# A change to a kernel

A Trainium2 kernel in raw Bass. Each change is traced through the code before it is run; then its result is given, and at the end why.

## The inputs

From the reference program:

~~~python
D_MODEL = 1024
BATCH = 1
SEQ = 512
DEPTH = 2
DEC_BATCH = 8
DEC_SEQ = 4
PAST_LEN = 1024
PAGE_SIZE = 128
HA_HEADS = 4
HA_DK = 128
HA_DV = 128
HB_HEADS = 8
HB_DIM = 64
HC_HEADS = 4
HC_DK = 128
HC_DV = 128
CONV_W = 4
PEER_HEADS = 8
PEER_TOPK = 16
N_KEYS = 128
N_EXPERTS = N_KEYS * N_KEYS
PEER_QDIM = 256
LIN_CHUNK = 64
Q_BLOCK = 128
PEER_BLOCK = 128
EPS = 1e-6
A_W = HA_HEADS * HA_DK
A_V = HA_HEADS * HA_DV
B_W = HB_HEADS * HB_DIM
C_K = HC_HEADS * HC_DK
C_V = HC_HEADS * HC_DV
CONV_CH = 2 * C_K + C_V
IN_WIDTH = 2 * A_W + 2 * A_V + 3 * B_W + HB_HEADS + 2 * C_K + 2 * C_V + 2 * HC_HEADS + 3 * D_MODEL
kernel_name = "hybrid_hgrn2_fox_gdn_peer_adaln_step"
~~~

The reference program's inputs, by name, type and shape:

~~~text
x_prompt: float32 [1, 512, 1024]
x_sample: float32 [8, 4, 1024]
c_prompt: float32 [1, 1024]
c_sample: float32 [8, 1024]
cache_fox_k: float32 [2, 80, 128, 8, 64]
cache_fox_v: float32 [2, 80, 128, 8, 64]
cache_fox_logf: float32 [2, 80, 128, 8]
page_table: int32 [8, 8]
state_hgrn: float32 [2, 8, 4, 128, 128]
state_gdn: float32 [2, 8, 4, 128, 128]
state_gdn_conv: float32 [2, 8, 3, 1536]
w_ada: float32 [2, 1024, 6144]
b_ada: float32 [2, 6144]
norm_mix: float32 [2, 1024]
norm_ffn: float32 [2, 1024]
w_in: float32 [2, 1024, 8720]
hgrn_lb_logits: float32 [2, 512]
hgrn_norm: float32 [2, 128]
fox_b_f: float32 [2, 8]
fox_q_norm: float32 [2, 64]
fox_k_norm: float32 [2, 64]
gdn_conv_w: float32 [2, 4, 1536]
gdn_a_log: float32 [2, 4]
gdn_dt_bias: float32 [2, 4]
gdn_norm: float32 [2, 128]
w_br_a: float32 [2, 512, 1024]
w_br_b: float32 [2, 512, 1024]
w_br_c: float32 [2, 512, 1024]
w_out: float32 [2, 1024, 1024]
peer_w_q: float32 [2, 1024, 2048]
peer_keys: float32 [2, 2, 128, 128]
peer_u: float32 [2, 16384, 1024]
peer_v: float32 [2, 16384, 1024]
~~~

## The kernel

This version passes the check below. Parts that the changes do not touch are left out, as marked.

~~~python
import itertools
import numpy as np
import concourse.bass as bass
from concourse import mybir
ALU = mybir.AluOpType
ACT = mybir.ActivationFunctionType
F32 = mybir.dt.float32
U32 = mybir.dt.uint32
I32 = mybir.dt.int32
AX = mybir.AxisListType
P = 128
DM = 1024
DC = DM // P
# ... lines 14 to 16 left out
T = TP + TSA
HT = T // 2
NT = TP // P
H = 4
# ... lines 21 to 24 left out
NK = 128
# ... lines 26 to 32 left out
RING = 4
G_ADA, G_Z, G_GT, G_LM, G_BR, G_OUT, G_Q = 4, 11, 6, 8, 4, 2, 4
# ... lines 35 to 38 left out
B_Q = B_OUT + G_OUT
G_W = B_Q + G_Q
G_U, G_V = 32, 32
# ... lines 42 to 54 left out
    for t_, (kind, n) in enumerate(LATE):
# ... lines 56 to 61 left out
LATE_HALVES = [(m, s) for m, s in enumerate(LATE_STEPS) if s and s[4] == 0]
# ... lines 63 to 72 left out
def gate_tile(n):
    return (W_GT * RING) + n // 3 * 5 + (0, 2, 3)[n % 3]
def branch_tile(n):
    return (W_GT * RING) + n // 2 * 5 + (1, 4)[n % 2]
# ... lines 77 to 89 left out
    _o += _w
NPR = _o
C_CN = NSLOT * T
C_W = C_CN + NCN
NTILE = 13
C_SQ = C_W + NTILE * 512
# ... lines 96 to 102 stand in the diff
BLOCKS = (0, 2, 3, 1, 4)
PCOL = (TD, TD + P, 0, P, TG)
GCOL = {0: 0, 1: P, 4: 2 * P, 2: 288, 3: 288 + P}
C_SC = 36 * T
C_IN2 = 89 * TG
C_SVI = 106 * TG
C_CD = C_SVI + 2176
C_TK = C_CD + 2048
N_U1, N_U2, N_U3 = 54, 54, 20
U_FIRST, U_AT_OUT = 18, N_U1 + 24
U_OPEN = -(-N_U3 // RING) * RING + RING
assert N_U1 % 3 == N_U2 % 3 == 0 and N_U1 + N_U2 + N_U3 == NK and C_SC + 3 * DM <= C_IN2 and C_IN2 + 3 * DM <= C_SVI
assert C_IX + TG <= NAR and C_TK + 11 * P <= C_UO and C_UO + 3 * DM <= NK * TD
def row_order():
# ... lines 117 to 131 stand in the diff
LAST_DOT = {b: max(RANK[n] for n in V_ROWS if ROWS[n][0] == "u" and ROWS[n][1] == b) for b in (0, 1)}
def shape_constants():
    s, t = np.arange(P)[:, None], np.arange(P)[None, :]
    x = s ^ t
    c = np.zeros((P, NCN), np.float32)
    def put(name, a):
# ... lines 138 to 160 left out
    rows = np.arange(64)[:, None, None]
# ... lines 162 to 170 left out
def build(nc, a, o):
    sb = lambda name, shape, dt=F32: nc.alloc_sbuf_tensor(name, shape, dt)
    AR = sb("arena", [P, NAR])
    xT = sb("xT", [P, DC, T])
    hflat = sb("hT", [P, DC * T])
    hT = hflat[:, :].rearrange("p (c t) -> p c t", c=DC)
    hD = hflat[:, 0:DC * TD].rearrange("p (c t) -> p c t", c=DC)
    hG = hflat[:, DC * TD:DC * T].rearrange("p (c t) -> p c t", c=DC)
    ring = sb("ring", [P, RING, DC, P])
    ident = sb("ident", [P, P])
    ones = sb("ones", [P, P])
    iota = sb("iota", [P, P])
# ... lines 183 to 188 left out
    epsc = sb("epsc", [P, 3])
    rs8 = sb("rs8", [P, 2, HB])
    PS = nc.alloc_psum_tensor("PS", [P, 8, 512], F32)
# ... lines 192 to 201 left out
    KBETA, QE = Is, GAs
# ... lines 203 to 206 left out
    MT = AR[0:9, 0:6 * DM]
# ... lines 208 to 210 left out
    pair = lambda b: PS[:, b:b + 2, 0:HT]
    WB = AR[:, 0:NK * TD].rearrange("p (i t) -> p i t", t=TD)
    WBt = AR[:, 0:NK * TD].rearrange("p (i t) -> p t i", t=TD)
    ROf = RO[:, :, :].rearrange("p j t -> p (j t)")
    ROd = ROf[:, 0:3 * TD].rearrange("p (j t) -> p j t", j=3)
    GW = ROf[:, 3 * TD:3 * TD + 544]
# ... lines 217 to 227 stand in the diff
    vlaid = vrows.rearrange("(g r j) (d n) -> g d j r n", r=8, j=NK, n=P)
    urows = nc.dram_tensor("u_rows", [NK * NK, DM], F32, kind="Internal").ap()
    ulaid = urows.rearrange("(i e f) (a n) -> i a f e n", e=4, f=32, n=2 * P)
    TABLE = {"u": urows, "v": vrows}
    u_tile = lambda m: m + N_U3 if m < N_U1 + N_U2 else m - N_U1 - N_U2
    def u_in(m):
        o_ = (36 * T if m < N_U1 else C_IN2) + DM * (m % 3)
        return AR[:, o_:o_ + DM]
    def u_out(m):
        o_ = ((C_W + 5 * 512, C_W + 7 * 512, 44 * T) if m < N_U1 else (C_UO, C_UO + DM, C_UO + 2 * DM))[m % 3]
        return AR[:, o_:o_ + DM]
# ... lines 239 to 242 left out
    GST = [SQ[2][:, 0:HT], SQ[2][:, HT:T]]
    GIN = [ZALL[:, 20 + b, :] for b in range(6)]
    HST = [wide(2 * b, 1024).rearrange("p (a n) -> p a n", a=2) for b in range(2)]
    GST2 = [KBETA[:, 2 * b:2 * b + 2, 0:512] for b in range(2)]
    state = lambda st, q: st[:, q // 4, (q % 4) * P:(q % 4 + 1) * P]
    HTK = {0: PS[:, 0:2, :], 1: PS[:, 4:6, :]}
# ... lines 249 to 256 stand in the diff
    RC = sb("RC", [P, 4])
    rtmp = sb("rtmp", [P, 34])
    SM = rtmp
    CO = RO[:, 2, 0:324].rearrange("p (n t) -> p n t", n=12)
    iota16 = iota[:, 0:16]
    BF = [hflat[:, TP * h:TP * (h + 1)] for h in range(HB)]
# ... lines 263 to 266 left out
    class Sig:
        def __init__(self, name, n, first=0):
            self.sem, self.n, self.first, self.name = nc.alloc_semaphore(name), n, first, name
        def at(self, l, k):
            return l * self.n + (k + self.first)
    sem = nc.alloc_semaphore
    ring_full = [sem(f"ring_full{s}") for s in range(RING)]
    ring_used = [sem(f"ring_used{s}") for s in range(RING)]
# ... lines 275 to 323 left out
    sc_mm, sc_s, sc_us = Sig("key_scores_mm", 9), Sig("key_scores_ready", 9), Sig("key_scores_used", 9)
    tk_v, sx_e, rt_v = Sig("best_centred", 1), Sig("best_exp", 1), Sig("routes_ready", 1)
    vn_ld = Sig("v_rows_laid", 16 * NK)
    ul_ld = [Sig(f"u_tile_loaded{b}", 16 * (N_U1 + N_U2) // 3) for b in range(3)]
    ut_v = Sig("u_tile_turned", NK)
    us_st = [Sig(f"u_tile_stored{b}", 64 * len(range(b, NK, 3))) for b in range(3)]
# ... lines 330 to 340 stand in the diff
    PTAB = RO[0:1, 2, 448:512].bitcast(I32)
    LG = AR[:, 6 * T:6 * T + 1056]
    k_pages = lambda q: AR[:, 12 * T + (q % 2) * 4096:12 * T + (q % 2 + 1) * 4096].rearrange("p (c s) -> p c s", c=4)
    QBD = AR[:, 4 * T:4 * T + 1024].rearrange("p (q c m) -> p q c m", q=NSEQ, c=4)
    seq_probs = lambda q: wide(7 + 3 * (q % 2), 1056)
    PTS = [W[0][:, 0:288], W[1][:, 0:288]]
# ... lines 347 to 350 left out
    def v_page(q, pg):
        if q % 2:
            return hflat[:, pg * 512:(pg + 1) * 512]
        o_ = (28 if pg < 4 else 44) * T + pg % 4 * 512
        return AR[:, o_:o_ + 512]
    def tiles_in(l, k):
        return (l * G_ALL + k + 1) * 16
    def tiles_used(l, k):
        return l * G_ALL + k + 1
# ... lines 360 to 362 left out
    def _(sp):
        with sp.Fori(0, L) as l:
            with sp.Fori(0, B_Z) as k:
                for s in range(RING):
                    sp.wait_ge(ring_used[s], l * G_ALL + k)
                    sp.dma_start(ring[:, s, :, :], a["wst"][(l * G_W + k) * RING + s]).then_inc(ring_full[s], 16)
            for n in range(G_Z * RING):
                k, s = B_Z + n // RING, n % RING
                sp.wait_ge(ring_used[s], l * G_ALL + k)
                sp.dma_start(ring[:, s, :, :], a["wst"][(l * G_W + W_Z + Z_ORDER[n // RING]) * RING + s]).then_inc(ring_full[s], 16)
            def gate_store(t_, hf):
# ... lines 374 to 376 left out
                sp.dma_start(gate_rows[LATE[t_][1]][:, hf * HT:(hf + 1) * HT], GST[hf]).then_inc(gt_st[hf].sem, 16)
            def branch_load(n):
                sp.wait_ge(ring_used[n % 4], l * G_ALL + B_BR + n // 4)
                sp.dma_start(ring[:, n % 4, :, :], a["wst"][l * (G_W * RING) + branch_tile(n)]).then_inc(ring_full[n % 4], 16)
            for t_ in range(NLZ, len(LATE) + 4):
                for m in range(NK * (t_ - NLZ) // (len(LATE) + 4 - NLZ), NK * (t_ - NLZ + 1) // (len(LATE) + 4 - NLZ)):
                    g8, d = m // DC, m % DC
                    sp.dma_start(vlaid[g8, d], a["uv"][l * 256 + (NK + d * 16 + g8)]).then_inc(vn_ld.sem, 16)
# ... lines 385 to 387 left out
                if t_ < len(LATE):
                    kind, n = LATE[t_]
                    sp.wait_ge(ring_used[t_ % 4], l * G_ALL + B_LT + t_ // 4)
                    sp.dma_start(ring[:, t_ % 4, :, :], a["wst"][l * (G_W * RING) + (gate_tile(n) if kind == "g" else G_ADA * RING + n)]).then_inc(ring_full[t_ % 4], 16)
# ... lines 392 to 423 left out
            with sp.Fori(B_OUT, G_W) as k:
                for s in range(RING):
                    sp.wait_ge(ring_used[s], l * G_ALL + k)
                    sp.dma_start(ring[:, s, :, :], a["wst"][(l * G_W + k) * RING + s]).then_inc(ring_full[s], 16)
            for n in range(U_OPEN):
                sp.wait_ge(ring_used[n % RING], l * G_ALL + (n // RING + G_W))
                sp.nop(nofuse=True)
                if RING <= n < N_U3 + RING:
                    sp.wait_ge(ut_v.sem, ut_v.at(l, N_U1 + N_U2 + n - RING + 1))
                    sp.nop(nofuse=True)
                sp.dma_start(ring[:, n % RING, :, :], a["uv"][l * 256 + n]).then_inc(ring_full[n % RING], 16)
            with sp.Fori(U_OPEN // RING, G_U + G_V) as k:
                for s in range(RING):
                    sp.wait_ge(ring_used[s], l * G_ALL + (k + G_W))
                    sp.dma_start(ring[:, s, :, :], a["uv"][(l * (G_U + G_V) + k) * RING + s]).then_inc(ring_full[s], 16)
    @block.gpsimd
    def _(g):
        for dst, src in ((xT[:, :, :], a["x"]), (ident[:, :], a["id"]), (ones[:, :], a["ones"]), (iota[:, :], a["iota"]),
                         (cT[:, :, :], a["c"]), (LB[:, :, :], a["lb"])):
            g.dma_start(dst, src).then_inc(init_ld, 16)
        half = lambda ap: ap.rearrange("p (a n) -> p a n", a=2)
        def seq_states_first(l, src, bufs):
            for h in range(2):
                g.dma_start(bufs[h], half(src[l, h])).then_inc(ss_ld[h].sem, 16)
        def seq_states(l, src, dst, base, bufs):
            for h in range(2, H):
# ... lines 450 to 454 left out
                g.dma_start(bufs[h % 2], half(src[l, h])).then_inc(ss_ld[h % 2].sem, 16)
# ... lines 456 to 466 left out
        def u_tiles(l, m0, m1):
            for b in range(3):
                u_load(l, u_tile(m0) + b, m0 + b)
            with g.Fori(0, (m1 - m0) // 3 - 1) as k:
                for b in range(3):
                    g.wait_ge(ut_v.sem, l * NK + k * 3 + (m0 + b + 1))
# ... lines 473 to 478 left out
        with g.Fori(0, L) as l:
# ... lines 480 to 537 left out
            g.dma_start(xkept, xflat).then_inc(xk_st.sem, 16)
            for m in range(N_U1 + N_U2, NK):
# ... lines 540 to 545 left out
            g.wait_ge(vn_ld.sem, vn_ld.at(l, 16 * NK))
# ... lines 547 to 549 left out
            g.wait_ge(xk_st.sem, xk_st.at(l, 16))
            g.nop(nofuse=True)
            for n, (table, blk, k) in enumerate(ROWS):
                if table == "u" and k == 0:
                    g.wait_ge(ix_r.sem, ix_r.at(l, blk + 1))
                    g.nop(nofuse=True)
                if n >= NBUF:
                    used = row_t if on_tensor(n - NBUF) else row_v
                    g.wait_ge(used.sem, used.at(l, RANK[n - NBUF]))
                    g.nop(nofuse=True)
                if n == N_SW + 2:
                    g.wait_ge(ring_used[RING - 1], tiles_used(l, G_W + G_U + G_V - 4))
                    g.nop(nofuse=True)
                if n == N_SW + NBUF:
                    g.dma_start(xflat, xkept).then_inc(xr_ld.sem, 16)
                g.indirect_dma_start(row_buf(n), None, TABLE[table],
                                     bass.IndirectOffsetOnAxis(ap=IDX[:, GCOL[blk] + k:GCOL[blk] + k + 1], axis=0)).then_inc(row_ld[n % NBUF].sem, 16)
        g.wait_ge(y_v.sem, y_v.at(L - 1, 1))
        g.nop(nofuse=True)
        g.dma_start(o["x"], xT[:, :, :]).then_inc(out_st.sem, 16)
# ... lines 570 to 572 left out
    def _(pe):
        mm = nc.tensor.matmul
        tr = nc.tensor.transpose
        def spread(row):
            return ident[:, row:row + 1].to_broadcast([P, P])
        def chunk_mm(dst, w, src):
            for hf in range(2):
                for c in range(DC):
                    i = mm(dst[:, hf, :], w[:, c, :], src[:, c, hf * HT:(hf + 1) * HT], start=(c == 0), stop=(c == DC - 1))
            return i
        def norm_mm(l, n, src):
            for c in range(DC):
# ... lines 585 to 587 left out
                for hf in range(2):
                    i = mm(PS[:, 4 + hf, 0:HT], ones[:, :], src[:, c, hf * HT:(hf + 1) * HT], start=(c == 0), stop=(c == DC - 1))
# ... lines 590 to 616 left out
        with pe.Fori(0, L) as l:
            pe.wait_ge(y_v.sem, y_v.at(l, 0))
            pe.nop(nofuse=True)
            def ada(k):
                for b in range(2):
                    pe.wait_ge(ad_s.sem, ad_s.at(l, k * 2 + (b - 1)))
                    for s in (2 * b, 2 * b + 1):
                        pe.wait_ge(ring_full[s], tiles_in(l, k))
                    for c in range(DC):
                        for j in range(2):
                            i = mm(PS[32 * j:32 * j + 9, b, 0:P], cT[:, c, :], ring[:, 2 * b + j, c, :], start=(c == 0), stop=(c == DC - 1))
                            if c == DC - 1:
                                i.then_inc(ring_used[2 * b + j], 1)
# ... lines 630 to 642 left out
            def late_upto(m1):
                nonlocal late_done, late_half
                for step in LATE_STEPS[late_done:m1]:
                    if step is None:
                        continue
                    kind, t_, n, hf, c = step
                    if c == 0:
                        if hf == 0 and kind != "turn":
                            pe.wait_ge(ring_full[t_ % 4], tiles_in(l, B_LT + t_ // 4))
# ... lines 652 to 662 left out
                    if kind == "m":
# ... lines 664 to 666 left out
                        i.then_inc(ring_used[t_ % 4], 1)
# ... lines 668 to 674 left out
                    else:
                        i = mm(PS[:, bank, 0:HT], ring[:, t_ % 4, c, :], hT[:, c, hf * HT:(hf + 1) * HT], start=(c == 0), stop=(c == DC - 1))
                        if c == DC - 1:
                            i.then_inc(ring_used[t_ % 4] if hf else lt_mm.sem, 1)
# ... lines 679 to 689 left out
            def z_tile(k, s):
                pe.wait_ge(ring_full[s], tiles_in(l, k + B_Z))
                pe.wait_ge(z_ev.sem, z_ev.at(l, k * 4 + (s - 1)))
                chunk_mm(pair(2 * (s % 2)), ring[:, s, :, :], hT).then_inc(ring_used[s], 1)
# ... lines 694 to 778 left out
            for j in range(8):
                h, row, src = (j % 4, 12, 1) if j < 4 else (j % 4, 8, 4)
# ... lines 781 to 951 left out
            def fox_scores(t):
# ... lines 953 to 962 left out
                for e in range(2):
                    mm(PS[:, FS[t % 2][e], i * P:N], ident[:, :], cn("neg"), start=False, stop=True, skip_group_check=True).then_inc(fs_mm.sem, 1)
# ... lines 965 to 1065 left out
            with pe.Fori(0, 2) as kc:
                for c4 in range(4):
                    for st in range(3):
# ... lines 1069 to 1071 left out
                        if st != 1:
                            pe.wait_ge(ring_full[ys % 4], tiles_in(l, kc * 2 + (B_BR + ys // 4)))
                        src = (Qs, QBs, VCs)[st]
# ... lines 1075 to 1078 left out
                        i.then_inc(ring_used[ys % 4] if st else mg_mm.sem, 1)
            pe.wait_ge(mg_v.sem, mg_v.at(l, 24))
            pe.nop(nofuse=True)
            with pe.Fori(0, 2) as k:
                for s in range(RING):
                    pe.wait_ge(ring_full[s], tiles_in(l, k + B_OUT))
                    pe.wait_ge(wo_v.sem, wo_v.at(l, k * 4 + (s - 1)))
                    chunk_mm(pair(2 * (s % 2)), ring[:, s, :, :], MG).then_inc(ring_used[s], 1)
            norm_mm(l, 1, XSQ)
            def query_tile(k, s, first=False):
                pe.wait_ge(ring_full[s], tiles_in(l, k + B_Q))
# ... lines 1090 to 1100 left out
                i.then_inc(ring_used[s], 1)
            keys = pr("keys").rearrange("p (a n) -> p a n", a=2)
            def head_scores(h):
# ... lines 1104 to 1108 left out
                for n, p in enumerate(BLOCKS[:4]):
# ... lines 1110 to 1113 left out
            for j in range(16):
                query_tile(j // RING, j % RING, j == 0)
# ... lines 1116 to 1120 left out
            for j in range(16):
                i = mm(PS[32 * (j // 4):32 * (j // 4) + 32, 4, (j % 4) * P:(j % 4 + 1) * P], QP[:, j, TG:TD], keys[:, j % 2, :], start=True, stop=True)
# ... lines 1123 to 1125 left out
            def token_major(blk, src, c):
                for hf in range(2):
                    dst = HTK[blk][:, hf, :].rearrange("p (a c b) -> p a c b", a=2, c=DC)[:, :, c, :]
                    i = mm(dst, src, ident[:, 64 * hf:64 * hf + 64].rearrange("p (a b) -> p a b", a=2), start=True, stop=True)
                return i
            for c in range(DC):
# ... lines 1132 to 1156 stand in the diff
                pe.nop(nofuse=True)
                if g >= 2:
# ... lines 1159 to 1175 stand in the diff
                for k in range(4):
                    for s in range(RING):
                        pe.wait_ge(ring_full[s], tiles_in(l, (d * 2 + b) * 4 + k + (G_W + G_U)))
                        for j in range(8):
                            row = (k * 4 + s) * 8 + j
                            i = mm(PS[:, 2 + b, 0:TD], ring[:, s, j, :], WB[:, row, :], start=(row == 0), stop=(row == NK - 1))
                        i.then_inc(ring_used[s], 1)
            def turned(n, blk):
                pe.wait_ge(ya_s.sem, ya_s.at(l, n + 1))
                pe.nop(nofuse=True)
                for c in range(DC):
                    i = tr(HTK[blk][:, c // 4, (c % 4) * P:(c % 4 + 1) * P], YT[blk][:, c * P:(c + 1) * P], ident[:, :])
                i.then_inc(yt_mm.sem, 1)
            with pe.Fori(0, 2) as d:
# ... lines 1190 to 1197 left out
    NV = nc.vector
    @block.vector
    def _(v):
        tt, ts, stt, cp = NV.tensor_tensor, NV.tensor_scalar, NV.scalar_tensor_tensor, NV.tensor_copy
        bc = lambda ap, shape: ap.to_broadcast(shape)
# ... lines 1203 to 1230 left out
        for g_ in (att_cp, mg_v, wo_v, y_v, yd_v):
            v.drain().then_inc(g_.sem, g_.first)
        def modulated(h, sh, sc, c):
            ts(h, h, MOD[:, sc + c, 0:1], MOD[:, sh + c, 0:1], ALU.mult, ALU.add).then_inc(h_r.sem, 1)
# ... lines 1235 to 1293 left out
        with v.Fori(0, L) as l:
            def turn_u(m, k=0):
                n = m - N_U1 - N_U2
                if n < 0:
                    v.wait_ge(ul_ld[m % 3].sem, k * 16 + ul_ld[m % 3].at(l, 16 * (m // 3 + 1)))
                    src = u_in(m).rearrange("p (c e f) -> p e c f", c=DC, e=4)
                else:
                    v.wait_ge(ring_full[n % RING], tiles_in(l, G_W + n // RING))
                    src = ring[:, n % RING, :, :].rearrange("p c (e f) -> p e c f", e=4)
# ... lines 1303 to 1306 left out
                NV.transpose(u_out(m).rearrange("p (e c b) -> p e c b", e=4, c=DC), src).then_inc(ut_v.sem, 1)
# ... lines 1308 to 1337 left out
            for lv in range(8):
                for p in range(5 if lv < 3 else 4):
# ... lines 1340 to 1343 left out
                    src = PS[0:w, 4 + n % 4, 0:4 * w].rearrange("p (h t) -> p h t", h=H)
# ... lines 1345 to 1427 left out
            def seq_blocks(dst, src):
                tt(dst.rearrange("p (q n) -> p q n", q=NSEQ), bc(src.unsqueeze(1), [P, NSEQ, P]),
                   bc(cn("sm").unsqueeze(2), [P, NSEQ, P]), ALU.mult).then_inc(bd_r.sem, 1)
# ... lines 1431 to 1482 left out
            for j in range(8):
# ... lines 1484 to 1487 left out
                src, dst = (KCs, KBETA) if j < 4 else (QCs, QE)
# ... lines 1489 to 1598 left out
            def fox_scale(i):
# ... lines 1600 to 1606 left out
                tt(W[10].rearrange("p (h d) -> p h d", h=HB), PS[:, 4 + i % 2, :].rearrange("p (h d) -> p h d", h=HB),
                   bc(rs8[:, i % 2, :].unsqueeze(2), [P, HB, 64]), ALU.mult).then_inc(fn_r.sem, 1)
# ... lines 1609 to 1626 left out
            for c in range(4):
                rows = slice(32 * c, 32 * c + 32)
# ... lines 1629 to 1690 left out
            with v.Fori(0, 2) as kc:
                for c4 in range(4):
                    if c4 < 3:
                        turn_u(N_U1 + c4, kc)
                    for st in range(3):
# ... lines 1696 to 1702 left out
                        else:
                            v.wait_ge(ring_used[ys % 4], tiles_used(l, kc * 2 + (B_BR + ys // 4)))
# ... lines 1705 to 1713 left out
            with v.Fori(0, 2) as k:
                for s in range(RING):
                    v.wait_ge(ring_used[s], tiles_used(l, k + B_OUT))
# ... lines 1717 to 1723 left out
            order = {0: 0, 1: 1}
            at, turned = 0, N_U1 + N_U2
            def row():
                nonlocal at
                n = V_ROWS[at]
                at += 1
                table, blk, k = ROWS[n]
                buf, one = row_buf(n), DOT[:, GCOL[blk] + k:GCOL[blk] + k + 1]
                if table == "v" and k == 0:
                    cols = slice(GCOL[blk], GCOL[blk] + P)
                    v.wait_ge(dot_s.sem, dot_s.at(l, order[blk] + 1))
                    v.nop(nofuse=True)
                    tt(DOT[:, cols], DOT[:, cols], GW[:, cols], ALU.mult)
                    v.drain()
                v.wait_ge(row_ld[n % NBUF].sem, row_ld[n % NBUF].at(l, 16 * (n // NBUF + 1)))
                v.nop(nofuse=True)
                if table == "u":
                    i = NV.tensor_tensor_reduce(buf, buf, htk(blk), 1.0, 0.0, ALU.mult, ALU.add, one)
# ... lines 1742 to 1749 stand in the diff
                    i = stt(htk(blk), buf, one, htk(blk), ALU.mult, ALU.add)
                i.then_inc(row_v.sem, 1)
            def rows(n1):
                while at < n1:
                    row()
            def between(known):
                nonlocal turned
                if turned < NK:
                    turn_u(turned)
                    turned += 1
                elif at < known:
                    row()
            def top16(src, val, idx, hook):
                def best(lo):
                    for j, (x, y) in enumerate(zip(src, val)):
# ... lines 1765 to 1768 left out
                def places(lo):
                    for j, (x, y, z) in enumerate(zip(src, val, idx)):
# ... lines 1771 to 1775 left out
                for j, (x, y) in enumerate(zip(src, val)):
# ... lines 1777 to 1801 left out
            def topk(n, p, known):
# ... lines 1803 to 1829 left out
                for which, pos in ((0, AF), (1, BF)):
                    e2 = AR[:, C_CD:C_CD + 256 * nh].rearrange("p (n a) -> p n a", a=16)
                    e3 = AR[:, C_CD:C_CD + 256 * nh].rearrange("p (h k a) -> p h k a", h=nh, k=16)
                    tt(e2, bc(pos.unsqueeze(2), [P, m, 16]), bc(iota16.unsqueeze(1), [P, m, 16]), ALU.is_equal)
                    between(known)
                    between(known)
                    v.drain()
                    tt(e3, e3, bc(si[:, :, which, :].unsqueeze(2), [P, nh, 16, 16]), ALU.mult)
                    between(known)
                    between(known)
                    v.drain()
                    NV.tensor_reduce(IJ[which], e2, AX.X, ALU.add)
                    between(known)
                    between(known)
                    v.drain()
                if p in order:
                    stt(IJ[0], IJ[0], 128.0, IJ[1], ALU.mult, ALU.add)
                    v.drain()
                    cp(IDX[:, GCOL[p]:GCOL[p] + m], IJ[0])
                    v.drain().then_inc(ix_r.sem, 1)
            for h in range(8):
                head_best(h)
# ... lines 1852 to 1862 stand in the diff
            NV.tensor_reduce(SM[:, :], g3, AX.X, ALU.add)
            v.drain()
            NV.reciprocal(SM[:, :], SM[:, :])
            v.drain()
            tt(g3, g3, bc(SM[:, :].unsqueeze(2), [P, 34, 16]), ALU.mult)
            v.drain()
# ... lines 1869 to 1898 stand in the diff
                v.nop(nofuse=True)
# ... lines 1900 to 1906 stand in the diff
                v.wait_ge(yd_v.sem, yd_v.at(l, c + 1))
# ... lines 1908 to 1914 stand in the diff
            v.wait_ge(ring_used[RING - 1], tiles_used(l, G_W + G_U + G_V - 1))
            v.nop(nofuse=True)
            residual(DC - 1, 40 + DC - 1, (TG, TD), PS[:, 3, 0:TD])
            v.drain().then_inc(yd_v.sem, 1)
            gathered_out(1)
            v.drain().then_inc(y_v.sem, 1)
    @block.scalar
    def _(s_):
        act = nc.scalar.activation
        copy = lambda out, in_: act(out, in_, ACT.Copy)
# ... lines 1925 to 1928 left out
        for g_ in (z_ev, ad_s, qj_s, gl_s):
            s_.drain().then_inc(g_.sem, g_.first)
        def rms(l, n):
            s_.wait_ge(ms_mm.sem, ms_mm.at(l, n + 1))
            act(halves(SQ[3 * n]), pair(4), ACT.Sqrt, bias=epsc[:, 0:1], scale=1.0 / DM).then_inc(rt_r.sem, 1)
        def headnorm(l, g, bias):
            base, R = HN_BASE[g], HN_ROWS[g]
            for n, (slot, _, _, _, _) in enumerate(HN[g]):
# ... lines 1937 to 1940 left out
            act(halves(SQ[3][0:R, :]), PS[0:R, 4:6, 0:HT], ACT.Sqrt, bias=bias[0:R, :], scale=HN_SCALE[g]).then_inc(hn_rt.sem, 1)
        with s_.Fori(0, L) as l:
            s_.wait_ge(y_v.sem, y_v.at(l, 0))
            act(XSQ, xT[:, :, :], ACT.Square).then_inc(sq_r.sem, 1)
            def ada_row(k, b):
                s_.wait_ge(ring_used[2 * b + 1], tiles_used(l, k))
                copy(MT[:, bass.ds((k * 2 + b) * 256, P)], PS[0:9, b, 0:P])
                copy(MT[:, bass.ds((k * 2 + b) * 256 + P, P)], PS[32:41, b, 0:P]).then_inc(ad_s.sem, 1)
# ... lines 1949 to 1956 left out
            copy(halves(ZS), PS[0:16, 6:8, 0:HT]).then_inc(zs_r.sem, 1)
            for n in range(4):
                s_.wait_ge(ring_used[n], tiles_used(l, B_Z))
                act(halves(Fs[:, n, :]), pair(2 * (n % 2)), ACT.Sigmoid)
                act(halves(Ks[:, n, :]), pair(2 * (n % 2)), ACT.Sigmoid, scale=-1.0).then_inc(z_ev.sem, 1)
            for k in range(4, NZ):
                g = Z_ORDER[k // 4]
                s_.wait_ge(ring_used[k % 4], tiles_used(l, B_Z + k // 4))
                act(halves(ZALL[:, 4 * (g + 1) + k % 4, :]), pair(2 * (k % 2)), ACT.Silu if g < 4 else ACT.Copy).then_inc(z_ev.sem, 1)
# ... lines 1966 to 1972 left out
            def late_taken(m1):
                nonlocal late_done, late_first
                while late_done < len(LATE_HALVES) and late_half_end(late_done) <= m1:
                    kind, t_, n, hf, _ = LATE_HALVES[late_done][1]
                    bank = 2 + late_done % 2
                    if kind == "g" and n:
                        s_.wait_ge(gt_st[hf].sem, gt_st[hf].at(l, 16 * n))
# ... lines 1980 to 1982 left out
                    else:
                        s_.wait_ge(ring_used[t_ % 4], tiles_used(l, B_LT + t_ // 4))
                    if kind == "z":
                        copy(ZALL[:, S_QB + n, hf * HT:(hf + 1) * HT], PS[:, bank, 0:HT]).then_inc(z_ev.sem, 1)
                    elif kind == "g":
                        copy(GST[hf], PS[:, bank, 0:HT]).then_inc(lh_s.sem, 1)
                    elif kind == "m":
                        copy(MST[n % 12], PS[:, bank, 0:P]).then_inc(lh_s.sem, 1)
                    else:
                        copy(MODL[:, 8 * n:8 * n + 8, :].rearrange("p m q -> p (m q)"), PS[:, bank, 0:72]).then_inc(lh_s.sem, 1)
# ... lines 1993 to 1996 left out
            for p in range(5):
# ... lines 1998 to 2002 left out
                copy(W[7 + p % 2][0:w, :], PS[0:w, 1, :]).then_inc(hv_cp.sem, 1)
# ... lines 2004 to 2023 left out
            for p in range(5):
# ... lines 2025 to 2030 left out
                for m, dst, b in ((3, 5, 7), (4, 7, 4), (5, 5, 6), (6, 6, 1), (8, 10, 0)):
                    late_taken(late_at("gdn", p * 18 + m - 1))
                    s_.wait_ge(g_mm.sem, g_mm.at(l, M0 + m))
                    copy(Wn(dst), bk(b)).then_inc(g_s.sem, 1)
                late_taken(late_at("gdn", p * 18 + 15))
                s_.wait_ge(g_mm.sem, g_mm.at(l, M0 + 16))
                copy(W[1][:, 0:n4], PS[:, 4, 0:n4]).then_inc(g_s.sem, 1)
                late_taken(late_at("gdn", p * 18 + 16))
                if p < NT:
                    s_.wait_ge(g_mm.sem, g_mm.at(l, M0 + 17))
                    copy(W[11][:, :], PS[:, 5, :]).then_inc(g_s.sem, 1)
                    late_taken(late_at("gdn", p * 18 + 18))
                else:
                    for h in range(H):
                        s_.wait_ge(gu_mm.sem, gu_mm.at(l, h + 1))
                        copy(W[11][0:32, h * P:(h + 1) * P], PS[0:32, 5, h * P:(h + 1) * P]).then_inc(gu_s.sem, 1)
# ... lines 2047 to 2049 left out
            for p in range(5):
                w = NTS[p][1]
                s_.wait_ge(fv_mm.sem, fv_mm.at(l, p + 1))
                copy(W[p][0:w, :], PS[0:w, p % 2, :]).then_inc(fv_cp.sem, 1)
            for h in range(HB):
                s_.wait_ge(bf_mm.sem, bf_mm.at(l, h + 1))
                copy(BF[h], PS[:, FS[h // 2 % 2][h % 2], 0:TP]).then_inc(bf_cp.sem, 1)
            for j in range(4 * HB):
                i, h = j // HB, j % HB
                if h == 4 and i:
                    s_.wait_ge(ft_mm.sem, ft_mm.at(l, i))
                    copy(QBs[:, :, (i - 1) * P:i * P], PS[:, 4 + (i - 1) % 2, :].rearrange("p (c t) -> p c t", c=4)).then_inc(ft_cp.sem, 1)
# ... lines 2062 to 2067 left out
            copy(QBs[:, :, 3 * P:4 * P], PS[:, 5, :].rearrange("p (c t) -> p c t", c=4)).then_inc(ft_cp.sem, 1)
            def seq_exp(q):
# ... lines 2070 to 2073 left out
                act(seq_probs(q), PS[:, B:B + 3, :].rearrange("p a b -> p (a b)")[:, 0:PAST + TSA], ACT.Exp,
                    bias=nmx[:, q % 2:q % 2 + 1], accum_out=rs8[:, q % 2, 0:1]).then_inc(qs_ex.sem, 1)
            def seq_copy(q):
                s_.wait_ge(qt_mm.sem, qt_mm.at(l, q + 1))
                copy(QBs[:, :, TP + q * TS:TP + (q + 1) * TS], PS[:, 3 + q % 2, P:P + 16].rearrange("p (c t) -> p c t", c=4)).then_inc(qt_cp.sem, 1)
# ... lines 2079 to 2094 left out
            def head_scores(h):
# ... lines 2096 to 2098 left out
                o_, b, w = C_SC + DM * (h % 3), 4 + 2 * (h % 2), DM if h < 8 else 512
                copy(AR[:, o_:o_ + w], PS[:, b:b + 2, :].rearrange("p a b -> p (a b)")[:, 0:w]).then_inc(sc_s.sem, 1)
            for j in range(16):
                s_.wait_ge(ring_used[j % RING], tiles_used(l, j // RING + B_Q))
                copy(QP[:, j, 0:TD], PS[:, 2 * (j % 2), 0:TD])
                copy(QP[:, j, TD:T], PS[:, 2 * (j % 2) + 1, 0:TG]).then_inc(qj_s.sem, 1)
# ... lines 2105 to 2108 left out
            def dots(k0, k1):
                with s_.Fori(k0 // 4, k1 // 4) as k:
                    for s in range(RING):
                        s_.wait_ge(ring_used[s], tiles_used(l, k + G_W))
                        act(WB[:, bass.ds(k * 4 + s, 1), :].rearrange("p i t -> p (i t)"), PS[:, 2 + s % 2, 0:TD], ACT.Gelu_apprx_tanh).then_inc(gl_s.sem, 1)
            dots(0, 68)
# ... lines 2115 to 2152 stand in the diff
                copy(YD[c], PS[:, 2 + c % 2, 0:TD]).then_inc(yd_v.sem, 1)
            for c in range(4):
                dense_kept(c)
            s_.wait_ge(row_v.sem, row_v.at(l, RANK[ROWS.index(("v", 0, P - 1))]))
            copy(YT[0], htk(0)).then_inc(ya_s.sem, 1)
            s_.wait_ge(yt_mm.sem, yt_mm.at(l, 1))
            for c in range(4, DC - 1):
                dense_kept(c)
            s_.wait_ge(ring_used[RING - 1], tiles_used(l, G_W + G_U + G_V - 4))
            s_.wait_ge(ya_v.sem, ya_v.at(l, 1))
            copy(YT[1], htk(1)).then_inc(ya_s.sem, 1)
    block_cm.__exit__(None, None, None)
def kernel(**inp):
# ... lines 2166 to 2174 left out
    xs = np.concatenate([A["x_prompt"].reshape(TP, DM), A["x_sample"].reshape(TSA, DM)], 0)
# ... lines 2176 to 2182 left out
    col, at = {}, 0
# ... lines 2184 to 2239 left out
    def rows(x):
        return np.moveaxis(x, -3, -1).swapaxes(-3, -2).reshape(x.shape[:-3] + (x.shape[-1], -1))
# ... lines 2242 to 2252 left out
~~~

## The check

Each version is built for the chip and then run in the instruction-level simulator with its race detector on. The run must end, and the outputs must be finite and agree with the reference within bounds. A version can fail by a data race, a semaphore race, a deadlock, NaN or inf, wrong values, a read of memory that it has not written, or a refusal by the build. The simulator fills memory that was never written with NaN and refuses most reads of bytes that still belong to an earlier tile.

## Change 1, to the kernel above

~~~diff
--- before.py
+++ after.py
@@ -96,7 +96,7 @@
 TG = 2 * P
 TD = T - TG
 C_UO = 32768
-NBUF = 6
+NBUF = 5
 C_DOT = NK * TD
 C_IX = C_DOT + TG
 NAR = C_SQ + 4 * T
@@ -117,15 +117,18 @@
     u = {b: [("u", b, k) for k in range(P)] for b in range(2)}
     v = {b: [("v", b, k) for k in range(P)] for b in range(2)}
     order = u[0] + u[1][:N_EARLY]
-    for g in range(N_OH):
+    for g in range(N_LEFT):
         order += [v[0][g], u[1][N_EARLY + g]]
-    return order + u[1][N_EARLY + N_OH:] + v[0][N_OH:] + v[1]
-N_EARLY = 32
+    return order + u[1][N_EARLY + N_LEFT:] + v[0][N_LEFT:] + v[1]
+N_EARLY = 92
 N_OH = TD // 4
+I_RT, I_OH = 80, 84
+N_IN_U = NK - I_OH
+N_LEFT = N_OH - N_IN_U
 ROWS = row_order()
 NROW = len(ROWS)
-N_SW = (NROW - 24) // NBUF * NBUF
-on_tensor = lambda n: ROWS[n][0] == "v" and ROWS[n][1] == 0 and ROWS[n][2] < N_OH
+N_SW = (NROW - 12) // NBUF * NBUF
+on_tensor = lambda n: ROWS[n][0] == "v" and ROWS[n][1] == 0 and ROWS[n][2] < N_LEFT
 T_ROWS = [n for n in range(NROW) if on_tensor(n)]
 V_ROWS = [n for n in range(NROW) if not on_tensor(n)]
 RANK = {n: i + 1 for g in (T_ROWS, V_ROWS) for i, n in enumerate(g)}
@@ -217,11 +220,11 @@
     IDX = AR[:, C_IX:C_IX + TG].bitcast(U32)
     DOT = AR[:, C_DOT:C_DOT + TG]
     xflat = xT[:, :, :].rearrange("p c t -> p (c t)")
-    ROW_G = [hflat[:, DC * TD + DM * i:DC * TD + DM * (i + 1)] for i in range(2)]
+    ROW_G = [hflat[:, DC * TD:DC * TD + DM]]
     ROW_X = ROW_G + [xflat[:, DM * i:DM * (i + 1)] for i in range(4)]
     ROW_W = ROW_G + [AR[:, DM * i:DM * (i + 1)] for i in range(4)]
     row_buf = lambda n: (ROW_X if n < N_SW else ROW_W)[n % NBUF]
-    DG = [hflat[:, 2048 + P * i:2048 + P * (i + 1)] for i in range(2)]
+    DG = [xflat[:, 4 * DM + P * i:4 * DM + P * (i + 1)] for i in range(2)]
     YD = [hflat[:, TD * c:TD * (c + 1)] for c in range(DC - 1)]
     xkept = nc.dram_tensor("x_kept", [P, DC * T], F32, kind="Internal").ap()
     vrows = nc.dram_tensor("v_rows", [NK * NK, DM], F32, kind="Internal").ap()
@@ -249,8 +252,13 @@
     htk = lambda blk: HTK[blk].rearrange("p a b -> p (a b)")
     YT = {0: hflat[:, 4 * TD:4 * TD + DM], 1: AR[:, 4 * DM:5 * DM]}
     DIJ = {2: xflat[:, 4 * DM:4 * DM + 2 * P], 3: pr("keys"), 4: ROf[:, 3 * TD + 544:3 * TD + 544 + 2 * TSA]}
+    OHX = [hflat[:, DC * TD + DM + 512 * i:DC * TD + DM + 512 * (i + 1)].rearrange("p (t j) -> p t j", t=4) for i in range(2)]
     OHJ = [hflat[:, 512 * i:512 * (i + 1)].rearrange("p (t j) -> p t j", t=4) for i in range(2)]
     OHI = [hflat[:, 1024 + 512 * i:1024 + 512 * (i + 1)].rearrange("p (t j) -> p t j", t=4) for i in range(2)]
+    row_oh = lambda g: OHX[0] if g < N_IN_U else OHJ[g % 2]
+    col_oh = lambda g: OHX[1] if g < N_IN_U else OHI[g % 2]
+    NG = GW[:, GCOL[4]:GCOL[4] + TD]
+    ohp = lambda g: PS[:, 6 + g % 2, :].rearrange("p (i t) -> p i t", t=4)
     EGL = RO[:, 2, 400:448].rearrange("p (h n) -> p h n", h=H)
     CT = RO[:, 1, 0:400].rearrange("p (n k r) -> p n k r", n=5, k=5)
     nmx = sb("nmx", [P, 4])
@@ -330,11 +338,12 @@
     ht_mm, ix_r = Sig("gathered_tokens_turned", 1), Sig("expert_rows_known", 2)
     rr_mm, rr_s = Sig("routes_t_mm", 2), Sig("routes_t_ready", 2)
     oj_s, oi_v, oh_mm, w_ev = Sig("row_onehots_ready", N_OH), Sig("onehots_ready", N_OH), Sig("weights_mm", N_OH), Sig("weights_ready", N_OH)
+    w_cp, wu_v = Sig("weights_copied", N_IN_U), Sig("tile_weighted", N_IN_U - 1)
     gl_s = Sig("expert_gelu", NK, 2)
     yd_v = Sig("dense_out_added", 8, 2)
     row_ld = [Sig(f"expert_row_loaded{b}", 16 * len(range(b, NROW, NBUF))) for b in range(NBUF)]
     row_v, row_t = Sig("row_used_by_vector", len(V_ROWS)), Sig("row_used_by_tensor", len(T_ROWS))
-    dot_s, dot_v, dg_s = Sig("dots_activated", 2), Sig("first_row_weights_ready", 1), Sig("row_diagonal_ready", N_OH)
+    dot_s, dot_v, dg_s = Sig("dots_activated", 2), Sig("first_row_weights_ready", 1), Sig("row_diagonal_ready", N_LEFT)
     xk_st, xr_ld = Sig("x_kept", 16), Sig("x_loaded_again", 16)
     ya_v, ya_s, yt_mm = Sig("gathered_out_ready", 1), Sig("gathered_out_copied", 2), Sig("gathered_out_t_mm", 2)
     y_v = Sig("layer_done", 1, 1)
@@ -1132,25 +1141,13 @@
                 for blk in (0, 1):
                     i = token_major(blk, hG[:, c, blk * P:(blk + 1) * P], c)
             i.then_inc(ht_mm.sem, 1)
-            with pe.Fori(0, G_U) as k:
-                for s in range(RING):
-                    pe.wait_ge(ring_full[s], tiles_in(l, k + G_W))
-                    pe.wait_ge(gl_s.sem, gl_s.at(l, k * 4 + (s - 1)))
-                    for c in range(DC):
-                        i = mm(PS[:, 2 + s % 2, 0:TD], ring[:, s, c, :], hD[:, c, :], start=(c == 0), stop=(c == DC - 1))
-                    i.then_inc(ring_used[s], 1)
-            pe.wait_ge(gl_s.sem, gl_s.at(l, NK))
-            pe.nop(nofuse=True)
-            pe.wait_ge(rt_v.sem, rt_v.at(l, 1))
-            pe.nop(nofuse=True)
-            for p in (2, 3):
-                for j, src in enumerate((DIJ[p][:, 0:P], DIJ[p][:, P:2 * P], GW[:, GCOL[p]:GCOL[p] + P])):
-                    i = tr(PS[:, p, j * P:(j + 1) * P], src, ident[:, :])
-                i.then_inc(rr_mm.sem, 1)
-            pe.wait_ge(rr_s.sem, rr_s.at(l, 2))
-            pe.nop(nofuse=True)
-            for g in range(N_OH):
-                b = g % 2
+            def u_pass(k, s):
+                pe.wait_ge(ring_full[s], tiles_in(l, k + G_W))
+                pe.wait_ge(gl_s.sem, gl_s.at(l, k * 4 + (s - 1)))
+                for c in range(DC):
+                    i = mm(PS[:, 2 + s % 2, 0:TD], ring[:, s, c, :], hD[:, c, :], start=(c == 0), stop=(c == DC - 1))
+                i.then_inc(ring_used[s], 1)
+            def one_hots(g):
                 pe.wait_ge(oi_v.sem, oi_v.at(l, g + 1))
                 pe.nop(nofuse=True)
                 pe.wait_ge(oj_s.sem, oj_s.at(l, g + 1))
@@ -1159,17 +1156,41 @@
                     pe.wait_ge(w_ev.sem, w_ev.at(l, g - 1))
                     pe.nop(nofuse=True)
                 for j in range(4):
-                    i = mm(PS[:, 2 + b, :].rearrange("p (i t) -> p t i", t=4)[:, j, :], OHJ[b][:, j, :], OHI[b][:, j, :], start=True, stop=True)
+                    i = mm(ohp(g)[:, :, j], row_oh(g)[:, j, :], col_oh(g)[:, j, :], start=True, stop=True)
                 i.then_inc(oh_mm.sem, 1)
-                n = T_ROWS[g]
+            with pe.Fori(0, I_RT // RING) as k:
+                for s in range(RING):
+                    u_pass(k, s)
+            pe.wait_ge(rt_v.sem, rt_v.at(l, 1))
+            pe.nop(nofuse=True)
+            for p in (2, 3):
+                for j, src in enumerate((DIJ[p][:, 0:P], DIJ[p][:, P:2 * P], GW[:, GCOL[p]:GCOL[p] + P])):
+                    i = tr(PS[:, 4 + p, j * P:(j + 1) * P], src, ident[:, :])
+                i.then_inc(rr_mm.sem, 1)
+            for m in range(I_RT, NK):
+                if m - 2 > I_OH:
+                    pe.wait_ge(wu_v.sem, wu_v.at(l, m - 2 - I_OH))
+                    pe.nop(nofuse=True)
+                u_pass(m // RING, m % RING)
+                if m == I_OH:
+                    pe.wait_ge(rr_s.sem, rr_s.at(l, 2))
+                    pe.nop(nofuse=True)
+                if m >= I_OH:
+                    one_hots(m - I_OH)
+            for g in range(N_IN_U, N_OH):
+                one_hots(g)
+                r = g - N_IN_U
+                n = T_ROWS[r]
                 pe.wait_ge(row_ld[n % NBUF].sem, row_ld[n % NBUF].at(l, 16 * (n // NBUF + 1)))
                 pe.nop(nofuse=True)
-                pe.wait_ge(dg_s.sem, dg_s.at(l, g + 1))
+                pe.wait_ge(dg_s.sem, dg_s.at(l, r + 1))
                 pe.nop(nofuse=True)
                 for hf in range(2):
-                    i = mm(HTK[0][:, hf, :], DG[b], row_buf(n)[:, hf * 512:(hf + 1) * 512], start=(g == 0), stop=(g == N_OH - 1))
+                    i = mm(HTK[0][:, hf, :], DG[r % 2], row_buf(n)[:, hf * 512:(hf + 1) * 512], start=(r == 0), stop=(r == N_LEFT - 1))
                 i.then_inc(row_t.sem, 1)
             pe.wait_ge(w_ev.sem, w_ev.at(l, N_OH))
+            pe.nop(nofuse=True)
+            pe.wait_ge(wu_v.sem, wu_v.at(l, N_IN_U - 1))
             pe.nop(nofuse=True)
             def out_chunk(d, b):
                 pe.wait_ge(yd_v.sem, yd_v.at(l, d * 2 + (b - 1)))
@@ -1742,8 +1763,8 @@
                 elif k == 0:
                     i = ts(htk(blk), buf, one, None, ALU.mult)
                 else:
-                    if blk == 0 and k == N_OH:
-                        v.wait_ge(row_t.sem, row_t.at(l, N_OH))
+                    if blk == 0 and k == N_LEFT:
+                        v.wait_ge(row_t.sem, row_t.at(l, N_LEFT))
                         v.nop(nofuse=True)
                     v.wait_ge(row_v.sem, row_v.at(l, at - 1))
                     v.nop(nofuse=True)
@@ -1852,11 +1873,11 @@
             head_best(8)
             v.wait_ge(ht_mm.sem, ht_mm.at(l, 1))
             v.nop(nofuse=True)
-            for n, (p, known) in enumerate(zip(BLOCKS, (0, P, P, P, P + N_EARLY))):
+            for n, (p, known) in enumerate(zip(BLOCKS, (0, P, P, P, P))):
                 topk(n, p, known)
             assert turned == NK
             v.drain().then_inc(tk_v.sem, 1)
-            rows(P + N_EARLY - 8)
+            rows(at + 8)
             v.wait_ge(sx_e.sem, sx_e.at(l, 1))
             v.nop(nofuse=True)
             g3 = GW.rearrange("p (h k) -> p h k", k=16)
@@ -1869,30 +1890,45 @@
             for j, src in enumerate((DIJ[4][:, 0:TSA], DIJ[4][:, TSA:2 * TSA], GW[:, GCOL[4]:GCOL[4] + TSA])):
                 NV.transpose(ROd[:, j, TG:TD], src)
             v.drain().then_inc(rt_v.sem, 1)
-            rows(P + N_EARLY)
+            def onehots(g):
+                if g == N_IN_U or g == N_IN_U + 1:
+                    v.wait_ge(oh_mm.sem, oh_mm.at(l, N_IN_U))
+                    v.nop(nofuse=True)
+                elif g:
+                    v.wait_ge(oh_mm.sem, oh_mm.at(l, g if g < N_IN_U else g - 1))
+                    v.nop(nofuse=True)
+                tt(col_oh(g), bc(iota[:, :].unsqueeze(1), [P, 4, P]), bc(ROd[:, 0, 4 * g:4 * g + 4].unsqueeze(2), [P, 4, P]), ALU.is_equal).then_inc(oi_v.sem, 1)
+            def weighted(g, m):
+                if g < N_IN_U:
+                    v.wait_ge(w_cp.sem, w_cp.at(l, g + 1))
+                else:
+                    v.wait_ge(oh_mm.sem, oh_mm.at(l, g + 1))
+                v.nop(nofuse=True)
+                z = WB[:, 0:m + 1, 4 * g:4 * g + 4]
+                tt(z, z, ohp(g)[:, 0:m + 1, :], ALU.mult).then_inc(w_ev.sem, 1)
+            first = at
+            v.wait_ge(rr_s.sem, rr_s.at(l, 2))
+            v.nop(nofuse=True)
+            for m in range(I_OH, NK):
+                g = m - I_OH
+                onehots(g)
+                rows(first + (P + N_EARLY - first) * (2 * g + 1) // (2 * N_IN_U))
+                v.wait_ge(gl_s.sem, gl_s.at(l, m + 1))
+                v.nop(nofuse=True)
+                if g:
+                    z = WB[:, m, 0:4 * g]
+                    tt(z, z, PS[:, 2 + m % 2, 0:4 * g], ALU.mult).then_inc(wu_v.sem, 1)
+                weighted(g, m)
+                rows(first + (P + N_EARLY - first) * (2 * g + 2) // (2 * N_IN_U))
             v.wait_ge(dot_s.sem, dot_s.at(l, 1))
             v.nop(nofuse=True)
             tt(DOT[:, 0:P], DOT[:, 0:P], GW[:, 0:P], ALU.mult)
             v.drain().then_inc(dot_v.sem, 1)
-            v.wait_ge(rr_s.sem, rr_s.at(l, 2))
-            v.nop(nofuse=True)
-            def onehots(g):
-                b = g % 2
-                if g >= 2:
-                    v.wait_ge(oh_mm.sem, oh_mm.at(l, g - 1))
-                    v.nop(nofuse=True)
-                for j in range(4):
-                    t_ = 4 * g + j
-                    i = ts(OHI[b][:, j, :], iota[:, :], ROd[:, 0, t_:t_ + 1], ROd[:, 2, t_:t_ + 1], ALU.is_equal, ALU.mult)
-                i.then_inc(oi_v.sem, 1)
-            onehots(0)
-            for g in range(N_OH):
+            onehots(N_IN_U)
+            for g in range(N_IN_U, N_OH):
                 if g + 1 < N_OH:
                     onehots(g + 1)
-                v.wait_ge(oh_mm.sem, oh_mm.at(l, g + 1))
-                v.nop(nofuse=True)
-                z = WB[:, :, 4 * g:4 * g + 4]
-                tt(z, z, PS[:, 2 + g % 2, :].rearrange("p (i t) -> p i t", t=4), ALU.mult).then_inc(w_ev.sem, 1)
+                weighted(g, NK - 1)
                 row()
             def gathered_out(blk):
                 v.wait_ge(yt_mm.sem, yt_mm.at(l, order[blk] + 1))
@@ -1900,7 +1936,7 @@
                 for c in range(DC):
                     z = xT[:, c, blk * P:(blk + 1) * P]
                     stt(z, HTK[blk][:, c // 4, (c % 4) * P:(c % 4 + 1) * P], MOD[:, 40 + c, 0:1], z, ALU.mult, ALU.add)
-            rows(RANK[N_SW + NBUF + 5])
+            rows(RANK[N_SW + NBUF + 1])
             v.wait_ge(xr_ld.sem, xr_ld.at(l, 16))
             v.nop(nofuse=True)
             for c in range(DC - 1):
@@ -1908,7 +1944,7 @@
                 v.nop(nofuse=True)
                 residual(c, 40 + c, (TG, TD), YD[c])
                 v.drain()
-                row()
+                rows(min(at + 1, len(V_ROWS)))
             gathered_out(0)
             rows(len(V_ROWS))
             v.drain().then_inc(ya_v.sem, 1)
@@ -2115,38 +2151,64 @@
             s_.wait_ge(sc_us.sem, sc_us.at(l, 9))
             s_.wait_ge(ut_v.sem, ut_v.at(l, N_U1 + N_U2))
             s_.nop(nofuse=True)
-            dots(68, 92)
+            dots(68, 76)
             s_.wait_ge(tk_v.sem, tk_v.at(l, 1))
             act(GW, GW, ACT.Exp).then_inc(sx_e.sem, 1)
             for b in range(3):
                 s_.wait_ge(us_st[b].sem, us_st[b].at(l, us_st[b].n))
                 s_.nop(nofuse=True)
-            dots(92, NK)
+            dots(76, I_RT)
+            for n, p in enumerate((2, 3)):
+                s_.wait_ge(rr_mm.sem, rr_mm.at(l, 2))
+                s_.nop(nofuse=True)
+                copy(ROd[:, :, n * P:(n + 1) * P], PS[:, 4 + p, 0:3 * P].rearrange("p (j t) -> p j t", j=3))
+                act(NG[:, n * P:(n + 1) * P], PS[:, 4 + p, 2 * P:3 * P], ACT.Copy, scale=-1.0)
+                if n:
+                    act(NG[:, TG:TD], ROd[:, 2, TG:TD], ACT.Copy, scale=-1.0)
+                s_.drain().then_inc(rr_s.sem, 1)
+            def row_onehots(g):
+                if g == N_IN_U + 1:
+                    s_.wait_ge(oh_mm.sem, oh_mm.at(l, N_IN_U))
+                elif g:
+                    s_.wait_ge(oh_mm.sem, oh_mm.at(l, g if g <= N_IN_U else g - 1))
+                for j in range(4):
+                    act(row_oh(g)[:, j, :], iota[:, :], ACT.Abs, bias=ROd[:, 1, 4 * g + j:4 * g + j + 1], scale=-1.0)
+                s_.drain()
+                for j in range(4):
+                    t_ = 4 * g + j
+                    i = act(row_oh(g)[:, j, :], row_oh(g)[:, j, :], ACT.Relu, bias=ROd[:, 2, t_:t_ + 1], scale=NG[:, t_:t_ + 1])
+                i.then_inc(oj_s.sem, 1)
+            dots(I_RT, I_OH)
+            row_onehots(0)
+            for m in range(I_OH, NK):
+                g, s = m - I_OH, m % RING
+                s_.wait_ge(ring_used[s], tiles_used(l, m // RING + G_W))
+                s_.nop(nofuse=True)
+                if g:
+                    act(PS[:, 2 + m % 2, 0:4 * g], PS[:, 2 + m % 2, 0:4 * g], ACT.Gelu_apprx_tanh)
+                act(WB[:, m, 4 * g:TD], PS[:, 2 + m % 2, 4 * g:TD], ACT.Gelu_apprx_tanh).then_inc(gl_s.sem, 1)
+                s_.wait_ge(oh_mm.sem, oh_mm.at(l, g + 1))
+                s_.nop(nofuse=True)
+                if m + 1 < NK:
+                    copy(WB[:, m + 1:NK, 4 * g:4 * g + 4], ohp(g)[:, m + 1:NK, :]).then_inc(w_cp.sem, 1)
+                else:
+                    s_.drain().then_inc(w_cp.sem, 1)
+                if m + 1 < NK:
+                    row_onehots(g + 1)
             def activated(blk):
                 cols = slice(GCOL[blk], GCOL[blk] + P)
                 s_.wait_ge(row_v.sem, row_v.at(l, LAST_DOT[blk]))
                 act(DOT[:, cols], DOT[:, cols], ACT.Gelu_apprx_tanh).then_inc(dot_s.sem, 1)
             activated(0)
-            for n, p in enumerate((2, 3)):
-                s_.wait_ge(rr_mm.sem, rr_mm.at(l, n + 1))
-                copy(ROd[:, :, n * P:(n + 1) * P], PS[:, p, 0:3 * P].rearrange("p (j t) -> p j t", j=3)).then_inc(rr_s.sem, 1)
-            def row_onehots(g):
-                if g >= 2:
-                    s_.wait_ge(oh_mm.sem, oh_mm.at(l, g - 1))
-                for j in range(4):
-                    act(OHJ[g % 2][:, j, :], iota[:, :], ACT.Abs, bias=ROd[:, 1, 4 * g + j:4 * g + j + 1], scale=-1.0)
-                s_.drain()
-                act(OHJ[g % 2], OHJ[g % 2], ACT.Relu, bias=epsc[:, 2:3], scale=-1.0).then_inc(oj_s.sem, 1)
-            s_.drain()
-            row_onehots(0)
-            row_onehots(1)
+            row_onehots(N_IN_U)
+            row_onehots(N_IN_U + 1)
             s_.wait_ge(dot_v.sem, dot_v.at(l, 1))
-            for g in range(N_OH):
-                if 0 < g < N_OH - 1:
-                    row_onehots(g + 1)
-                if g >= 2:
-                    s_.wait_ge(row_t.sem, row_t.at(l, g - 1))
-                act(DG[g % 2], ident[:, :], ACT.Copy, scale=DOT[:, g:g + 1]).then_inc(dg_s.sem, 1)
+            for r in range(N_LEFT):
+                if 0 < r < N_LEFT - 1:
+                    row_onehots(N_IN_U + r + 1)
+                if r >= 2:
+                    s_.wait_ge(row_t.sem, row_t.at(l, r - 1))
+                act(DG[r % 2], ident[:, :], ACT.Copy, scale=DOT[:, r:r + 1]).then_inc(dg_s.sem, 1)
             activated(1)
             def dense_kept(c):
                 s_.wait_ge(ring_used[RING - 1], tiles_used(l, G_W + G_U + 4 * c + 3))
~~~

### Trace

1. The hunks in order.
 - NBUF goes from 6 to 5.
 - `row_order` uses N_LEFT. N_EARLY goes from 32 to 92, and new constants are I_RT 80, I_OH 84, N_IN_U 44 and N_LEFT 72-44=28. N_SW becomes (NROW-12)//NBUF*NBUF.
 - ROW_G shrinks to one buffer, which changes ROW_X and ROW_W. DG moves to xflat at 4*DM.
 - OHX, NG and `ohp` (PSUM banks 6, 7) are new.
 - Signals w_cp and wu_v are new, and dg_s is shorter.
 - Tensor: the one-hot products interleave with u passes 84..127, and the route transposes go to banks 6 and 7.
 - Vector: k == N_LEFT in the row code, `known` and `rows(at + 8)`, a new interleaved loop, RANK[N_SW+NBUF+1], and a clamped `rows`.
 - Scalar: dots are split at 76, 80 and 84, with in-place gelu in PSUM, weight copies into WB, and weighted row one-hots.

2. Row counts. T is 544, TG 256 and TD 288. ROWS holds 128+92+2*28+8+100+128=512. N_SW=500//5*5=500. Tensor rows are n=220,222,...,274. The first 220 vector rows are all "u", so `rows(...)` reaching P+N_EARLY=220 at g=43 (88/88) is consistent.

3. Does OHX fit hflat? It starts at 2304+1024=3328 and ends at 4352, which is DC*T. ROW_G takes 2304..3328. hG was read before ht_mm, and vector waits for ht_mm before top-k. The regions are disjoint and in bounds.

4. Interleaved loop, m=84, g=0. Tensor runs u_pass(84), waits rr_s 2, then waits oi_v 1 and oj_s 1. Vector has issued `onehots(0)`. Scalar did `row_onehots(0)` before its loop. Scalar takes gelu of bank 2, increments gl_s, waits oh_mm 1, copies WB rows 85..127 of columns 0..3 and increments w_cp. Vector waits gl_s 85 and w_cp 1, then multiplies rows 0..84. No cycle is present.
 At m=100, g=16, scalar rewrites columns 0..63 of the PSUM row and puts columns 64.. into WB. Vector multiplies WB[100, 0:64] (weights copied earlier) by them.
 At m=127, g=43, nothing is copied, and the drain increments w_cp to 44. wu_v ends at 43=N_IN_U-1.

5. Is a u bank overwritten while vector reads it? Tensor's u_pass(m) writes bank 2+m%2 after `wu_v.at(l, m - 2 - I_OH)`. For m=87 that is 1, which is the product of m=85. This closes. Banks 6 and 7 are reused after w_ev g-1, and vector's `weighted` waited for w_cp first, so scalar and vector do not read the bank together. The transposes in banks 6 and 7 are all complete before scalar reads, by `rr_mm.at(l, 2)`.

6. Are OHJ and OHI (hflat 0..2048) written while hD is still read? Groups 44 and 45 on both engines wait oh_mm 44, issued on tensor after u_pass(127). The Trainium skill's tensor-engine page has matmuls completing in program order, so hD is free. Group 46 waits oh_mm 45, which releases group 44's buffer.

7. Is the arithmetic right? Relu(w - w*|j - route|) gives w on a match and at most 0 elsewhere for w >= 0, and GW holds normalised exponentials. NG covers GW columns 256..543. Block 4's columns are read by vector before rt_v, and blocks 2 and 3 by tensor before rr_mm 2. The copy of weights into rows above m and the product for rows up to m cover each element once.

8. Does the late phase deadlock? Vector row n=221+2r needs gather n, which follows tensor row r-2 and vector row r-3. Tensor row r needs dg_s r+1. Scalar for r=1 waits oh_mm 45, given by group 44. For r=27 no further one-hots are made, and the last group, 71, was made at r=26. Nothing waits forward.

9. DG at xflat 4096..4352 shares bytes with DIJ[2], read by tensor before rr_mm. Scalar writes DG after that. The gathers use xflat 0..4095. The reload of x at n=505 waits for row 500 by vector, and every tensor row was waited for by an earlier gather. This is ordered.

10. Now the switch of row buffers. `row_buf(n)` takes ROW_W for n>=500:
 - n=500: 500%5=0, ROW_G.
 - n=501: index 1, AR[:, 0:1024].
 - n=502: index 2, AR[:, 1024:2048].
 `WB = AR[:, 0:NK * TD]`, so n=501 overwrites WB rows 0..2 and part of row 3. The guard for this memory is the unchanged `if n == N_SW + 2:` with `g.wait_ge(ring_used[RING - 1], tiles_used(l, G_W + G_U + G_V - 4))`. That is n=502. With the old ROW_G of two entries and N_SW 486, n=488 was the first into AR, so +2 matched. Now n=501 goes out one row ahead of the guard.

11. Does another wait order n=501 after the reads of WB rows 0..3? The reads are `mm(PS[:, 2 + b, 0:TD], ring[:, s, j, :], WB[:, row, :], ...)` for each output chunk, the last at ring round 60 of 64. Gather 501 waits only for `row_v` of row 496. Vector reaches row 496 inside `rows(RANK[N_SW + NBUF + 1])`, before its first `yd_v` wait and before `gathered_out(0)` with yt_mm. Its earlier waits in that stretch are row loads, row_v, dot_s 2 and row_t 28. The row_t increments precede the output chunks on tensor. dot_s 2 comes from `activated(1)`, which scalar issues before `dense_kept`. None carries an output chunk's completion.
 Gather 500's guards are row 495 and nothing more. The ring wait first appears in gpsimd's stream at 502.

12. Is the clash only theoretical? Vector's rows and tensor's eight output chunks run side by side after w_ev 72, with no edge between them. Whatever the timing, a write to AR 0..1023 and the tensor reads of those bytes in the last chunk are unordered. If the write comes early, the dense output also takes expert-row data in place of weights.

13. Remaining places. n=502..504 follow the guard. YT[1] at AR 4096..5119 follows the same ring wait on scalar. The final `rows(min(at + 1, len(V_ROWS)))` avoids running past the end: at is 479 after row 506, with 5 left for 7 calls. This closes.

14. Weighing: the interleaved weight construction, its semaphores and the tensor-row pipeline close. The fault that stands is gather 501 into AR[:, 0:DM] without the ring wait that moved out of step with the shrunken ROW_G. It is missing on every schedule, so the race detector is expected to report a write of the arena against tensor reads of WB. Wrong values would be second.

Verdict before the run: it fails with a data race (chance of passing: 5 in 100).

### Result

The version failed with a data race.

~~~text
RaceCondition: Single-core race (core 0)
WRITE(arena) without proper synchronization with prior op READ(arena) which is PE instruction #6351, but this WRITE is only synchronized with PE instructions through #5446. The current op is SDMA packets on SWDGE queue 0 (qPoolDynamic) engines 0,1,2,3,4,5,6,7,8,9,10,11,12,13,14,15 (#1291 on engine 0).
Prior Instruction I-19477 :  PE Matmult wait:S[ring_full0]>=R[PE_tmp_19474] out=[dt.float32@PS_set+1536:[[4096, 128], [1, 288]]] in=[dt.float32@arena_set:[[37408, 128], [1, 288]], dt.float32@ring_set:[[4096, 128], [1, 128]]] start_tensor_calc=True stop_tensor_calc=False tile_size=(128, 128) tile_position=(0, 0) 
Current Instruction I-10124 :  PL DMACopy out=[dt.float32@arena_set:[[37408, 128], [1, 1024]]] in=[dt.float32@v_rows_set:[[1024, 16384], [1, 1024]], dt.uint32@arena_set+37365:[[37408, 128], [1, 1]], R[Pool_last_index_10122]] queue=qPoolDynamic mode=Copy oob_is_err=True cce_op=AluOpType.bypass single_packet=False ant_dge_precooked=False  update:S[expert_row_loaded1]+=16
~~~

## Trying a fix

Steps 10 and 11 found it: the WRITE is gather 501, 1024 elements at arena offset 0, signalling expert_row_loaded1 (501 % 5 = 1). PE #6351 reads WB row 0 into bank 3, yet ordering reaches only #5446. The repair must place the ring wait before gather 501.

~~~diff
--- before.py
+++ after.py
@@ -567,5 +567,5 @@
                     g.wait_ge(used.sem, used.at(l, RANK[n - NBUF]))
                     g.nop(nofuse=True)
-                if n == N_SW + 2:
+                if n == N_SW + len(ROW_G):
                     g.wait_ge(ring_used[RING - 1], tiles_used(l, G_W + G_U + G_V - 4))
                     g.nop(nofuse=True)
~~~

The condition now holds at n = 501. Slot 3 of round 60 is released after WB rows 24 to 31 of the last chunk, while the four arena buffers end inside row 14. Deadlock looks excluded: chunk 7 needs six scalar copies, which need vector rows only through 383. Row 500 still uses ROW_G. The reload at 505 and the second layer were possibly never reached, so a hidden fault there is the main risk. Chance of passing: 88 in 100.

The patched version passed the check.

The patched version passed, so the check no longer finds gather 501 unordered, and no second fault showed, as the forecast had allowed; it was not run on a chip. The patch cures the fault. It removes the unsafe overlap of gather 501 with the output chunks' reads of WB rows 0 to 3. It also holds the gather until the last chunk has read rows 4 to 31, which that gather does not touch. The forecast's argument against a deadlock also rests on where `turned` stands among the output chunks, in the left-out lines 1190 to 1197; the run that ended shows only that no deadlock occurred in the simulator. Gathers 502 to 504 already stood behind the same wait, and the printed code shows no other place to mend.

## Why change 1 failed

The deciding rule comes from the code and the message: an overwrite must be ordered after the last read. Before the change `ROW_G` had two entries and N_SW was 486, so the first AR row was 488, exactly N_SW + 2. A chip can be harmed, since nothing holds the gather back while TensorE still reads those weights. The Trainium skill's DMA page puts semaphore waits on the issuing sequencer, before dispatch.

The trace in hindsight. The forecast before the run was right. Step 10 decided it by listing which buffer rows 500, 501 and 502 take and setting that against `if n == N_SW + 2:`; step 11 ruled out the other waits, and the message bears both out. One phrase in step 12 is too strong: there are edges between vector's rows and tensor's chunks. `out_chunk` waits on `yd_v`, which scalar's `dense_kept` raises only after `activated(1)` and, from chunk 4 on, after `row_v` of the last first-block row. Those edges hold tensor behind vector and never gather 501 behind the last chunk, so the conclusion of step 12 stands. The patched version, which moves only that wait, bears out within the simulator the closures in steps 3 to 9 and 13. The wrong values that step 14 ranks second were not seen, since the run stopped at the race.

To carry over. When a change alters a list of rotating buffers or the row at which the list is switched, recompute the first row that lands in each reused region, and check that every guard of such a region, above all one written as a literal offset such as `N_SW + 2`, still comes before that row's DMA.
